# A change to a kernel

A Trainium2 kernel in raw Bass. Each change is traced through the code before it is run; then its result is given, and at the end why.

## The inputs

From the reference program:

~~~python
D_MODEL = 1024
BATCH = 1
SEQ = 128
DEPTH = 2
DEC_BATCH = 1
DEC_SEQ = 256
PAST_LEN = 128
GRID_W = 64
HEAD_DIM = 64
DIFF_HEADS = 4
GQA_HEADS = 8
GQA_KV_HEADS = 2
GQA_GROUP = GQA_HEADS // GQA_KV_HEADS
DIFF_WIDTH = DIFF_HEADS * 2 * HEAD_DIM
GQA_WIDTH = GQA_HEADS * HEAD_DIM
KV_WIDTH = GQA_KV_HEADS * HEAD_DIM
MIX_WIDTH = DIFF_WIDTH + GQA_WIDTH
IN_COLS = 3 * DIFF_WIDTH + GQA_WIDTH + 2 * KV_WIDTH
IN_SPLITS = (DIFF_WIDTH, 2 * DIFF_WIDTH, 3 * DIFF_WIDTH,
             3 * DIFF_WIDTH + GQA_WIDTH, 3 * DIFF_WIDTH + GQA_WIDTH + KV_WIDTH)
D_FF = 2816
N_EXPERTS = 8
TOP_K = 2
N_DENSE = (DEPTH + 1) // 2
N_MOE = DEPTH // 2
Q_BLOCK = 128
ROPE_THETA = 10000.0
EPS = 1e-6
DEEPNORM_ALPHA = (2 * DEPTH) ** 0.25
DEEPNORM_BETA = (8 * DEPTH) ** -0.25
kernel_name = "hybrid_diffusion_diffattn_gqa_moe_step"
~~~

The reference program's inputs, by name, type and shape:

~~~text
x_prompt: float32 [1, 128, 1024]
x_sample: float32 [1, 256, 1024]
cache_a_k: float32 [1, 2, 128, 4, 2, 64]
cache_a_v: float32 [1, 2, 128, 4, 128]
cache_b_k: float32 [1, 2, 128, 2, 64]
cache_b_v: float32 [1, 2, 128, 2, 64]
c: float32 [1, 1024]
c_ctx: float32 [1024]
w_ada: float32 [2, 1024, 6144]
b_ada: float32 [2, 6144]
w_in: float32 [2, 1024, 2304]
w_out: float32 [2, 1024, 1024]
diff_lambda: float32 [2, 4, 64]
diff_subln: float32 [2, 128]
qk_norm_gain: float32 [2, 2, 64]
ln_gain: float32 [2, 2, 1024]
ln_bias: float32 [2, 2, 1024]
w_ffn_gate: float32 [1, 1024, 2816]
w_ffn_up: float32 [1, 1024, 2816]
w_ffn_down: float32 [1, 2816, 1024]
w_router: float32 [1, 1024, 8]
w_moe_gate: float32 [1, 8, 1024, 2816]
w_moe_up: float32 [1, 8, 1024, 2816]
w_moe_down: float32 [1, 8, 2816, 1024]
~~~

## The kernel

This version passes the check below. Parts that the changes do not touch are left out, as marked.

~~~python
import math
from contextlib import ExitStack
import numpy as np
import concourse.bass as bass
from concourse import mybir
F32 = mybir.dt.float32
F32R = mybir.dt.float32r
I32 = mybir.dt.int32
ALU = mybir.AluOpType
ACT = mybir.ActivationFunctionType
AX = mybir.AxisListType.X
P = 128
D = 1024
KD = D // P
# ... lines 15 to 25 left out
NCH = F // FC
# ... lines 27 to 31 left out
TOKENS = NT * P
# ... lines 33 to 42 left out
C_ID, C_UP, C_ONES = 0, 128, 256
# ... lines 44 to 63 left out
LOADS = 4
# ... lines 65 to 67 left out
STEPS = 33
HELD = 4
# ... lines 70 to 77 left out
RESTS = 22
# ... lines 79 to 83 left out
def blocks_of(groups, tail, partner):
# ... lines 85 to 87 left out
    if partner:
        out.append((partner, WIDEST, 2 * groups + (tail > 0), 1))
    return out
def steps_of(blocks, paired):
    out = []
    for n, (at, sc, role) in enumerate(supers_of(paired)):
# ... lines 94 to 99 left out
        out += first + small + halves[0][len(first):] + [q for half in halves[1:] for q in half]
    return out
def is_split(ng):
    return ng in (1, 2)
# ... lines 104 to 176 left out
VARIANTS = SINGLES + [(groups, tail, partner) for groups in (1, 2) for tail in range(3) for partner in (1, 2)]
# ... lines 178 to 216 left out
def build(nc, x_prompt, x_sample, cache_a_k, cache_a_v, cache_b_k, cache_b_v, c, c_ctx, w_ada,
# ... lines 218 to 221 left out
    with ctx:
# ... lines 223 to 228 left out
        def sem(name):
            return ctx.enter_context(nc.semaphore(name))
# ... lines 231 to 252 left out
        hT, hT_parts = sb_two("hT", [P, KD, TOKENS])
# ... lines 254 to 266 left out
        lam_exp = sb("lam_exp", [P, 2])
# ... lines 268 to 335 left out
        hT_hi = o_parts[:, :, :].rearrange("p i d -> p (i d)")[:, 0:2 * D].rearrange("p (k t) -> p k t", k=KD)
# ... lines 337 to 341 left out
        mixed_end = hT[:, :, :].rearrange("p k t -> p (k t)")[:, 0:D]
# ... lines 343 to 345 left out
        before = small[:, 7 * NE * NE:8 * NE * NE].rearrange("p (a e) -> p a e", a=NE)
# ... lines 347 to 353 left out
        y_sb = qkv_flat[:, 4096:4096 + HELD * D].rearrange("p (b d) -> p b d", b=HELD)
        y_ctx, y_cond = y_sb, hT[:, :, :].rearrange("p k t -> p (k t)").rearrange("p (b d) -> p b d", b=3)
# ... lines 356 to 361 left out
        ps = ctx.enter_context(nc.psum_tensor("ps", [P, 8, 512], F32))
        ident = cst[:, C_ID:C_ID + P]
# ... lines 364 to 405 left out
        hidT_mm = sem("hidT_mm")
        hidT_copied = sem("hidT_copied")
        hidT_rest = sem("hidT_rest")
# ... lines 409 to 423 left out
        sched_ready = sem("sched_ready")
        hTok_mm = sem("hTok_mm")
        hTok_copied = sem("hTok_copied")
        slots_ready = sem("slots_ready")
        pick_ready = sem("pick_ready")
        table_cleared = sem("table_cleared")
        rows_scattered = sem("rows_scattered")
        x_stored = sem("x_stored")
        x_back = sem("x_back")
        rows_landed = sem("rows_landed")
        base_turned = sem("base_turned")
# ... lines 435 to 441 stand in the diff
        d_freed = sem("d_freed")
        y_mm = sem("y_mm")
        y_act = sem("y_act")
        y_dve = sem("y_dve")
        folded = sem("folded")
        hT_hi_ready = sem("hT_hi_ready")
        hT_lo_ready = sem("hT_lo_ready")
        sub_hi = sem("sub_hi")
        sub_lo = sem("sub_lo")
        sub_used = sem("sub_used")
        raw_down = sem("raw_down")
# ... lines 453 to 470 left out
        DENSE = NT * NCH
# ... lines 472 to 522 left out
        def parts_at(s):
            return [3] if s == 1 else [4, 5] if s == 2 else [s + 3] if s + 3 < DENSE else []
        def expert_loop(eng, at_top, run):
# ... lines 526 to 530 left out
            ahead = []
            last = len(VARIANTS) - 1
            with nc.body(f"{name}_top", valid_engines=on):
                t = nc.snap(count, min_val=0, max_val=NE - 1)
                variant = eng.value_load(sched[0:1, bass.ds(t + T_KIND, 1)], min_val=0, max_val=last)
                def hint(lo, hi):
                    if lo == hi:
                        ahead.append(eng.mark_branch_hint_location())
# ... lines 539 to 547 left out
                for k in tested[:-1]:
                    eng.br_eq(variant, k, on_true=f"{name}_size{k}", on_false=f"{name}_not{k}").branch_hint(ahead[k])
                    nc.switch_bb(f"{name}_not{k}")
                eng.br(f"{name}_size{tested[-1]}").branch_hint(ahead[tested[-1]])
            for k, (ng, tail, partner) in enumerate(VARIANTS):
                with nc.body(f"{name}_size{k}", valid_engines=on):
                    back = eng.mark_branch_hint_location()
                    top = NE - 2 if partner else NE - 1
                    run(nc.snap(count, min_val=0, max_val=top), ng, tail, partner)
                    nc.regs_alu(count, count, 2 if partner else 1, op=ALU.add)
# ... lines 558 to 563 left out
        def _(sp):
# ... lines 565 to 600 left out
            def freed(t, pos):
# ... lines 602 to 604 left out
                elif pos == GRANULES - 1:
                    sp.wait_ge(y_mm, t * HELD + HELD)
# ... lines 607 to 619 left out
            sp.wait_ge(sched_ready, 1)
# ... lines 621 to 639 left out
        def _(pool):
# ... lines 641 to 713 left out
            pool.wait_ge(rest_turned, NE)
# ... lines 715 to 740 left out
        def _(act):
            def copy_ada_row(l, j):
# ... lines 743 to 752 left out
                act.activation(dst, ps[:, piece_bank(l, j), :], ACT.Copy).then_inc(ada_row_copied, 1)
            def split_proj_weight(l, h):
# ... lines 755 to 765 left out
                act.activation(hi, value, ACT.Copy).then_inc(weight_hi, 1)
            def split_ffn_weight(q):
# ... lines 768 to 778 left out
                act.activation(hi, value, ACT.Copy).then_inc(weight_hi, 1)
# ... lines 780 to 784 left out
            def modulate_tile(l, i):
# ... lines 786 to 789 left out
                for kc in range(KD):
                    src = ps[:, 2 * i + kc // 4, P * (kc % 4):P * (kc % 4) + P]
                    ins = act.activation(hT[:, kc, P * i:P * i + P], src, ACT.Identity, bias=mod[:, 2 * s, kc, cd:cd + 1],
# ... lines 793 to 795 left out
                act.activation(hi[:, :, P * i:P * i + P], hT[:, :, P * i:P * i + P], ACT.Copy).then_inc(input_hi, 1)
            def modulate(l, which):
                h = l
                hi = None if which else proj_in_hi
                for kc in range(KD):
                    if kc % 2:
                        if hi is not None:
                            act.wait_ge(hT_dve, 4 * h + kc // 2 + 1)
                            act.activation(hi[:, kc, :], hT[:, kc, :], ACT.Copy).then_inc(input_hi, 1)
# ... lines 805 to 808 left out
                    act.activation(hT[:, kc, 0:P], ps[:, b, 0:P], ACT.Identity,
                                   bias=mod[:, 2 * which, kc, 0:1], scale=mod[:, 2 * which + 1, kc, 0:1])
                    act.activation(hT[:, kc, P:TOKENS], ps[:, b, P:TOKENS], ACT.Identity,
                                   bias=mod[:, 2 * which, kc, 1:2],
                                   scale=mod[:, 2 * which + 1, kc, 1:2]).then_inc(hT_act, 1)
                    if hi is not None:
                        act.wait_ge(hT_act, 4 * h + kc // 2 + 1)
                        act.activation(hi[:, kc, :], hT[:, kc, :], ACT.Copy).then_inc(input_hi, 1)
            def copy_qkv(l, place):
                n = ORDER[place]
                c0, w = PIECE_COLS[n]
                for i in range(NT):
# ... lines 821 to 826 left out
                    act.activation(dst, src, ACT.Copy).then_inc(qkv_copied, 1)
            def copy_qt(l, gs):
                for g in gs:
# ... lines 830 to 836 left out
                    act.activation(dst, ps[:, 4 + g % 4, 0:P * m].rearrange("p (h t) -> p h t", h=m),
                                   ACT.Copy).then_inc(qt_copied, 1)
# ... lines 839 to 850 left out
            def copy_pT(l, v):
# ... lines 852 to 858 left out
                act.activation(pT[:, v % 2, cc, 0:nk], ps[:, 4 + cc, 0:nk], ACT.Copy).then_inc(pT_act, 1)
            def copy_second_gate(l):
                for k in range(12, 16):
# ... lines 862 to 865 left out
                    act.activation(gate[:, k4 % 2, 512 * (k4 // 2):512 * (k4 // 2) + 512],
                                   ps[:, 6 + k % 2 if l else k4, :], ACT.Copy).then_inc(ada_exp_copied, 1)
            def copy_hiddenT(s, k, w):
                act.wait_ge(hidT_mm, s + 1)
                dst = (hidT_hi if w == FC else hidT)[:, k % 2, :, :].rearrange("p f t -> p (f t)")[:, 0:w]
                act.activation(dst, ps[:, 6 + k % 2, 0:w], ACT.Copy).then_inc(hidT_copied, 1)
            def silu(s, k, w):
                act.wait_ge(gu_mm, s + 1)
                act.activation(sil[:, k % 2, 0:w], ps[:, 6 + k % 2, 0:w], ACT.Silu).then_inc(sil_ready, 1)
            act.wait_ge(cond_loaded, 32)
            act.wait_ge(pads_cleared, 2)
            act.activation(cond[:, :, 0:2], cond_raw[:, :, :].rearrange("p a k -> p k a"), ACT.Silu).then_inc(silu_done, 1)
            for l in range(DEPTH):
# ... lines 879 to 891 left out
                act.activation(lam_exp[:, :], lam_sum[:, :], ACT.Exp).then_inc(lam_exps, 1)
# ... lines 893 to 912 left out
                for i in range(NT):
                    for hf in range(2):
                        act.wait_ge(oT_mm, 6 * l + 2 * i + hf + 1)
                        act.activation(proj_in_hi[:, 4 * hf:4 * hf + 4, P * i:P * i + P],
                                       ps[:, 2 * i + hf, :].rearrange("p (k t) -> p k t", k=4),
                                       ACT.Copy).then_inc(input_hi, 1)
# ... lines 919 to 927 left out
                else:
                    silu(0, 0, FC)
                    split_ffn_weight(2)
                    for s in range(1, DENSE + 1):
# ... lines 932 to 936 left out
                        if s < DENSE:
                            silu(s, s, FC)
                        if s == DENSE - 1:
# ... lines 940 to 945 left out
            for n, k in enumerate(HALF_ORDER):
                act.wait_ge(hTok_mm, n + 1)
                act.activation(h_rows[:, k // 2, 512 * (k % 2):512 * (k % 2) + 512], ps[:, 1 + k, :],
                               ACT.Copy).then_inc(hTok_copied, 1)
# ... lines 950 to 952 left out
            def load_row_block(at, tall, p0, i):
                act.dma_start(x[p0:p0 + tall, i, :], h_table[at, :]).then_inc(rows_landed, 16)
# ... lines 955 to 961 left out
            def base_columns(n):
                act.wait_ge(base_turned, n)
                act.activation(hT[:, 0:4, 0:P], ps[:, 6, :].rearrange("p (k t) -> p k t", k=4), ACT.Copy).then_inc(base_act, 1)
# ... lines 965 to 967 left out
            act.wait_ge(xT_mm, 16).then_inc(rows_landed, 16)
            load_row_block(slice(P, 2 * P), P, 0, 1)
            load_row_block(slice(2 * P, TOKENS), P, 0, 2)
            act.wait_ge(xT_mm, 16).then_inc(rows_landed, 16)
            act.wait_ge(rows_cleared, 16 * -(-ROWS_MAX // P))
            act.wait_ge(sched_ready, 1).then_inc(rows_out, STORES)
            act.wait_ge(sched_ready, 1).then_inc(y_act, HELD)
            def expert(t, ng, tail, partner):
                turns = 2 if partner else 1
                s0 = t * STEPS + DENSE
                blocks = blocks_of(ng, tail, partner)
                steps = steps_of(blocks, partner > 0)
                _, ends = ends_of(steps, blocks)
                def counted_to(k):
                    return 1 if k < len(steps) - 1 else 1 + turns * STEPS - len(steps)
                def silu_step(k):
                    _, _, sc, b, _ = steps[k]
                    rows, f = step_shape(sc, blocks[b][0])
                    act.wait_ge(gu_mm, s0 + (k + 1))
                    act.activation(hid_e[0:rows, k % 2, 0:f], ps[0:rows, 6 + k % 2, 0:f], ACT.Silu).then_inc(
                        sil_ready, counted_to(k))
                def copy_turned(k):
                    _, _, sc, b, _ = steps[k]
                    _, n = step_shape(sc, blocks[b][0])
                    dst = hidT_hi_e if k in in_parts else hidT_e
                    act.wait_ge(hidT_mm, s0 + (k + 1))
                    act.activation(dst[:, k % 2, 0:n], ps[:, 6 + k % 2, 0:n], ACT.Copy).then_inc(
                        hidT_copied, counted_to(k))
                in_parts = split_steps(steps, blocks) if is_split(ng) else []
                subs = subs_of(steps, blocks)[0] if is_split(ng) else []
                seen = set()
                def split_high(i):
                    pos, raw = sub_view(ring, subs[i])
                    if pos not in seen:
                        seen.add(pos)
                        act.wait_ge(ring_landed[pos % GRANULES], t * 32 + 32 * (pos // GRANULES + 1))
                    if i == 0:
                        act.wait_ge(rows_out, t * STORES + STORES)
                    if i >= HI_SLOTS:
                        act.wait_ge(sub_used, t * SUBS + (i - HI_SLOTS + 1))
                    act.activation(hi_slots[i % HI_SLOTS].rearrange("p (q f) -> p q f", q=4), raw, ACT.Copy).then_inc(
                        sub_hi, 1 if i < len(subs) - 1 else 1 + turns * SUBS - len(subs))
                def subs_before(k):
                    return [i for i, sub in enumerate(subs) if sub[1] == k]
                if not subs:
                    act.wait_ge(sched_ready, 1).then_inc(sub_hi, turns * SUBS)
                if turns > (ng > 0):
                    act.wait_ge(sched_ready, 1).then_inc(hT_hi_ready, turns - (ng > 0))
                for i in subs_before(1):
                    split_high(i)
                for k in range(1 if ng else 0, len(steps) + 1):
                    if k:
                        copy_turned(k - 1)
                    if k < len(steps):
                        ahead = subs_before(k + 1)
                        early = ahead[:2] if len(ahead) > 2 else []
                        for i in early:
                            split_high(i)
                        silu_step(k)
                        if k == 2 and partner:
                            act.wait_ge(rest_turned, t + 1)
                            act.wait_ge(rows_landed, t * (16 * LOADS) + 16 * LOADS)
                            act.wait_ge(rest_turned, t + 1).then_inc(rows_landed, 16 * LOADS)
                            next_rows(t + turns)
                        elif k == 2:
                            with act.If(t < NE - 1):
                                act.wait_ge(rest_turned, t + 1)
                                act.wait_ge(rows_landed, t * (16 * LOADS) + 16 * LOADS)
                                next_rows(t + turns)
                        for i in ahead[len(early):]:
                            split_high(i)
                if partner:
                    act.wait_ge(base_turned, t + 2).then_inc(base_act, 1)
                    base_columns(t + turns + 1)
# ... lines 1042 to 1051 stand in the diff
                act.wait_ge(rows_out, t * STORES + STORES)
                for n, k in enumerate(sorted(ends)):
                    b = ends[k]
                    kind, _, bank, _ = blocks[b]
                    count = 1 if n < len(blocks) - 1 else turns * HELD - len(blocks) + 1
                    act.wait_ge(y_mm, y0 + (n + 1))
                    if kind == 0:
                        ins = act.activation(y_sb[:, b, 0:512], ps[:, bank, :], ACT.Copy)
                    elif kind == 2:
                        ins = act.activation(y_sb[0:64, b, 0:512], ps[0:64, bank, :], ACT.Copy)
                    else:
                        ins = act.activation(y_sb[0:32, b, 0:256], ps[0:32, bank, 0:256], ACT.Copy)
                    ins.then_inc(y_act, count)
                def store_rows():
                    act.wait_ge(y_act, t * HELD + HELD * (turns + 1))
                    act.wait_ge(y_dve, t * HELD + HELD * (turns + 1))
# ... lines 1068 to 1071 left out
                        act.dma_start(y_rows[bass.ds(row, tall), :], y_sb[0:tall, b, :]).then_inc(rows_out, 16)
                        left -= 16
                    if left:
                        act.wait_ge(y_act, t * HELD + HELD * (turns + 1)).then_inc(rows_out, left)
                if partner:
                    store_rows()
                else:
                    with act.If(t < NE - 1):
                        store_rows()
                    with act.If(t == NE - 1):
                        for b in range(len(blocks)):
                            act.wait_ge(pick_turned, b + 1)
# ... lines 1084 to 1101 stand in the diff
                act.activation(x[:, i, :], ps[:, 2 * i:2 * i + 2, :].rearrange("p a n -> p (a n)"), ACT.Identity,
                               bias=shift[:, i:i + 1], scale=rstd[:, i:i + 1]).then_inc(normed, 1)
        @block.vector
        def _(dve):
            chain = [0]
            n_rstd = [0]
            def link(ins):
                chain[0] += 1
                ins.then_inc(dve_step, 1)
                dve.wait_ge(dve_step, chain[0])
            def rstd_of(width, mean_scale, src, meanwhile=lambda: None):
                dve.tensor_scalar(var_in[:, 0:width], src, mean_scale, EPS, ALU.mult, ALU.add).then_inc(var_ready, 1)
# ... lines 1114 to 1137 left out
            def tile_rest(l, i):
                part = (slice(None), slice(None), slice(P * i, P * i + P))
                input_rest(hT_parts[part], hT[part], (proj_in_hi if l else ffn_in_hi)[part])
            def modulate(l, which):
# ... lines 1142 to 1144 left out
                for kc in range(1, KD, 2):
                    dve.wait_ge(xT_mm, 8 * h + kc + 1)
                    b = 4 + kc % 2
                    dve.tensor_scalar(hT[:, kc, 0:P], ps[:, b, 0:P], mod[:, 2 * which + 1, kc, 0:1],
                                      mod[:, 2 * which, kc, 0:1], ALU.mult, ALU.add)
                    dve.tensor_scalar(hT[:, kc, P:TOKENS], ps[:, b, P:TOKENS], mod[:, 2 * which + 1, kc, 1:2],
                                      mod[:, 2 * which, kc, 1:2], ALU.mult, ALU.add).then_inc(hT_dve, 1)
                    if hi is not None:
                        for q in ([0] if kc == 1 else [kc - 2, kc - 1]):
                            input_rest(hT_parts[:, q, :], hT[:, q, :], hi[:, q, :])
                if hi is not None:
                    input_rest(hT_parts[:, KD - 1, :], hT[:, KD - 1, :], hi[:, KD - 1, :])
# ... lines 1157 to 1194 left out
            def lam(l):
# ... lines 1196 to 1202 left out
                link(dve.tensor_tensor(neg_lam[:, :], lam_exp[:, 1:2], lam_exp[:, 0:1], ALU.subtract))
# ... lines 1204 to 1309 left out
            for l in range(DEPTH):
# ... lines 1311 to 1368 left out
                else:
                    ffn_mul(0, 0, FC)
                    weight_rest(*ffn_part(2))
                    for s in range(1, DENSE + 1):
                        if s:
                            dve.wait_ge(hidT_copied, s)
                            b = (s - 1) % 2
                            dve.tensor_tensor(hidT_lo[:, b, :, :],
                                              ps[:, 6 + b, 0:FC].rearrange("p (f t) -> p f t", f=2),
                                              hidT_hi[:, b, :, :].bitcast(F32), ALU.subtract).then_inc(hidT_rest, 1)
# ... lines 1379 to 1382 left out
                        if s == DENSE - 1:
                            dense_norm([0])
                        if s < DENSE:
# ... lines 1386 to 1415 left out
            def base_columns(n):
                dve.wait_ge(base_turned, n)
                dve.tensor_copy(hT[:, 4:8, 0:P], ps[:, 7, :].rearrange("p (k t) -> p k t", k=4)).then_inc(base_dve, 1)
# ... lines 1419 to 1521 left out
            dve.tensor_copy(sched[:, :], table_f[:, :, :].rearrange("p a n -> p (a n)")).then_inc(sched_ready, 1)
# ... lines 1523 to 1540 left out
            dve.wait_ge(sched_ready, 1).then_inc(y_dve, HELD)
# ... lines 1542 to 1548 left out
            def fold(m):
                i, late = divmod(m, 2)
                dve.wait_ge(x_back, 16)
                dve.wait_ge(early_landed[m], 16)
                dve.scalar_tensor_tensor(out=early_rows, in0=early_rows,
                                         scalar=gate_late[:, i:i + 1] if late else row_gate[:, 0, i:i + 1],
                                         in1=gate[:, min(i, 1), :], op0=ALU.mult, op1=ALU.mult).then_inc(folded, 1)
                dve.wait_ge(folded, 2 * m + 1)
                dve.scalar_tensor_tensor(out=x[:, i, :], in0=x[:, i, :], scalar=1.0 if late else ALPHA, in1=early_rows,
                                         op0=ALU.mult, op1=ALU.add).then_inc(folded, 1)
            def picks_by_token(blocks):
                dve.wait_ge(hidT_copied, DENSE + NE * STEPS)
# ... lines 1561 to 1568 left out
            def gated_rows(blocks):
                dve.wait_ge(y_act, HELD * (NE + 1))
                dve.wait_ge(y_dve, HELD * (NE + 1))
# ... lines 1572 to 1576 left out
            def expert(t, ng, tail, partner):
                turns = 2 if partner else 1
                s0 = t * STEPS + DENSE
                blocks = blocks_of(ng, tail, partner)
                steps = steps_of(blocks, partner > 0)
                _, ends = ends_of(steps, blocks)
                in_parts = split_steps(steps, blocks) if is_split(ng) else []
                subs = subs_of(steps, blocks)[0] if is_split(ng) else []
                raw_gate_up, raw_downs, _ = raw_steps(steps, blocks)
                waited = set()
                def split_low(i):
                    _, raw = sub_view(ring, subs[i])
                    low = part_view(ring_parts, subs[i])
                    kind, _, n, _, _, _, _ = subs[i]
                    if (kind, n) not in waited:
                        waited.add((kind, n))
                        if kind == "gu" and n in raw_gate_up:
                            dve.wait_ge(gu_mm, s0 + (raw_gate_up[n] + 1))
                        if kind == "d" and n in raw_downs:
                            dve.wait_ge(raw_down, t * RAWS + (raw_downs[n] + 1))
                    dve.wait_ge(sub_hi, t * SUBS + (i + 1))
                    dve.tensor_tensor(low, raw, hi_slots[i % HI_SLOTS].rearrange("p (q f) -> p q f", q=4).bitcast(F32),
                                      ALU.subtract).then_inc(
                                          sub_lo, 1 if i < len(subs) - 1 else 1 + turns * SUBS - len(subs))
                def subs_before(k):
                    return [i for i, sub in enumerate(subs) if sub[1] == k]
                def turned_rest(k):
                    n = step_shape(steps[k][2], 0)[1]
                    dve.wait_ge(hidT_copied, s0 + (k + 1))
                    dve.tensor_tensor(hidT_lo_e[k % 2][:, 0:n], ps[:, 6 + k % 2, 0:n],
                                      hidT_hi_e[:, k % 2, 0:n].bitcast(F32), ALU.subtract).then_inc(
                                          hidT_rest, 1 if k != in_parts[-1] else 1 + turns * RESTS - len(in_parts))
                if subs:
                    dve.wait_ge(hT_hi_ready, t + 1)
                    dve.wait_ge(gu_mm, s0 + 1)
                    dve.tensor_tensor(hT_parts[:, :, 0:P * ng], hT[:, :, 0:P * ng], hT_hi[:, :, 0:P * ng].bitcast(F32),
                                      ALU.subtract).then_inc(hT_lo_ready, turns)
                    for i in subs_before(1):
                        split_low(i)
                else:
                    dve.wait_ge(sched_ready, 1).then_inc(sub_lo, turns * SUBS)
                    dve.wait_ge(sched_ready, 1).then_inc(hidT_rest, turns * RESTS)
                    dve.wait_ge(sched_ready, 1).then_inc(hT_lo_ready, turns)
                for k, (_, _, sc, b, _) in enumerate(steps):
                    rows, f = step_shape(sc, blocks[b][0])
                    if k == 0 and ng:
                        continue
                    if k - 1 in in_parts:
                        turned_rest(k - 1)
                    ahead = subs_before(k + 1)
                    early = ahead[:2] if len(ahead) > 2 else []
                    for i in early:
                        split_low(i)
                    dve.wait_ge(sil_ready, s0 + (k + 1))
# ... lines 1631 to 1643 stand in the diff
                if partner:
                    dve.wait_ge(base_turned, t + 2).then_inc(base_dve, 1)
                    base_columns(t + turns + 1)
                else:
                    with dve.If(t < NE - 1):
                        base_columns(t + turns + 1)
                if partner:
                    dve.wait_ge(rest_turned, t + 2).then_inc(rest_dve, 1)
                if ng == 0:
                    dve.wait_ge(rest_turned, t + 1).then_inc(rest_dve, 1)
                y0 = t * HELD + HELD * (turns - 1)
                dve.wait_ge(rows_out, t * STORES + STORES)
                for n, k in enumerate(sorted(ends)):
                    b = ends[k]
                    kind, _, bank, _ = blocks[b]
                    count = 1 if n < len(blocks) - 1 else turns * HELD - len(blocks) + 1
                    dve.wait_ge(y_mm, y0 + (n + 1))
                    if kind == 0:
                        ins = dve.tensor_copy(y_sb[:, b, 512:1024], ps[:, bank + 1, :])
                    elif kind == 2:
                        ins = dve.tensor_copy(y_sb[0:64, b, 512:1024], ps[64:128, bank, :])
                    else:
                        for c in range(1, 4):
                            ins = dve.tensor_copy(y_sb[0:32, b, 256 * c:256 * c + 256],
                                                  ps[32 * c:32 * c + 32, bank, 0:256])
                    ins.then_inc(y_dve, count)
                if not partner:
                    with dve.If(t == NE - 1):
                        gated_rows(blocks)
# ... lines 1673 to 1681 stand in the diff
            expert_loop(dve, first_product, expert)
            def variance(n):
                i = LAST_ORDER[n]
                dve.wait_ge(token_mm, n + 1)
                for a in range(2):
                    ins = dve.bn_stats(stats[:, a, :], ps[:, 2 * i + a, :])
                link(ins)
                link(dve.bn_aggr(mv_end[:, i, :], stats[:, :, :]))
                dve.tensor_scalar(var_in[:, i:i + 1], mv_end[:, i, 1:2], 1.0, EPS, ALU.mult, ALU.add).then_inc(var_ready, 1)
            def shift_of(i):
                n_rstd[0] += 1
# ... lines 1693 to 1709 left out
        def _(pe):
            def ada_rows(l, j, k, chunks=range(KD)):
                a = 12 * l + j
                if chunks[0] == 0:
# ... lines 1714 to 1716 left out
                    elif l and j < 4:
                        pe.wait_ge(hidT_rest, DENSE)
# ... lines 1719 to 1729 left out
            def ada_expand(l, k):
# ... lines 1731 to 1736 left out
                else:
                    half, cd = k % 4 // 2, k % 2
                    if k < 8:
                        pe.wait_ge(ada_row_copied, 12 * l + 4 + half + 1)
                        row = ada_row[:, :]
                    else:
                        pe.wait_ge(ada_row_copied, 12 * l + 12)
                        row = gate2_rows[:, half, :]
# ... lines 1745 to 1749 left out
            def turn_x_tile(l, i):
# ... lines 1751 to 1753 left out
                for kc in range(KD):
                    ins = pe.transpose(ps[:, 2 * i + kc // 4, P * (kc % 4):P * (kc % 4) + P], x[:, i, P * kc:P * kc + P], ident)
                ins.then_inc(x_turned, 1)
            def turn_x(l, which):
# ... lines 1758 to 1761 left out
                for kc in range(KD):
                    if kc >= 2:
                        pe.wait_ge(hT_dve if kc % 2 else hT_act, 4 * h + kc // 2)
                    for i in range(NT):
                        ins = pe.transpose(ps[:, 4 + kc % 2, P * i:P * i + P], x[:, i, P * kc:P * kc + P], ident)
# ... lines 1767 to 1775 left out
            def logits(kc):
                for i in range(NT):
                    ins = pe.matmul(ps[:, i, 0:NE], hT[:, kc, P * i:P * i + P], w_rt[:, kc, :],
# ... lines 1779 to 1803 left out
            def project(l, n):
# ... lines 1805 to 1810 left out
                for half in range(2):
                    project_half(l, 2 * n + half, [(3 * n + i) % 4 for i in range(NT)],
                                 bank_free if half == 0 else lambda i: None, qkv_mm)
            def turn_qk(l, gs):
                for g in gs:
# ... lines 1816 to 1822 left out
                    for m in range(1 if n in (4, "cb") else 4):
# ... lines 1824 to 1827 left out
                        ins = pe.transpose(ps[:, 4 + g % 4, P * m:P * m + P], src, ident)
# ... lines 1829 to 1839 left out
            def turn_p(l, v):
# ... lines 1841 to 1846 left out
                for cc in range(1 if pr < 4 else 2):
                    for kb in range(1 if i == 0 else 3):
                        ins = pe.transpose(ps[:, 4 + cc, P * kb:P * kb + P],
                                           prob[:, v % 2, cc, P * kb:P * kb + P], ident)
# ... lines 1851 to 1872 left out
            def gate_up(s, half):
                ch, i = divmod(s, NT)
                _, lo, hi = ffn_part(3 * ch + half)
# ... lines 1876 to 1878 left out
                for q in range(4):
                    kc = 4 * half + q
                    ins = split_products(ps[:, 6 + s % 2, :], ffn_in_hi[:, kc, t], hT_parts[:, kc, t], hi[:, q, :],
                                         lo[:, q, :], kc == 0, kc == KD - 1)
                if half:
                    ins.then_inc(gu_mm, 1)
            def turn_hidden(s, k):
                pe.wait_ge(hid_ready, s + 1)
                for f in range(2):
                    ins = pe.transpose(ps[:, 6 + k % 2, P * f:P * f + P], hid[:, k % 2, P * f:P * f + P], ident)
                ins.then_inc(hidT_mm, 1)
            def down(s):
                ch, i = divmod(s, NT)
                lo, hi = [w.rearrange("p (f n) -> p f n", f=2) for w in ffn_part(3 * ch + 2)[1:]]
                pe.wait_ge(hidT_rest, s + 1)
# ... lines 1894 to 1901 left out
            for l in range(DEPTH):
# ... lines 1903 to 1938 left out
                for i in range(NT):
                    for hf in range(2):
                        for m in range(4):
                            ins = pe.transpose(ps[:, 2 * i + hf, P * m:P * m + P],
                                               o[:, i, P * (4 * hf + m):P * (4 * hf + m) + P], ident)
# ... lines 1944 to 1963 left out
                if l == 0:
                    for s in range(DENSE + 1):
                        ch, i = divmod(s, NT)
                        if s < DENSE:
                            if i == 0:
                                pe.wait_ge(weight_lo, PROJ_HALVES + 3 * ch + 2)
                            if s >= 2:
                                pe.wait_ge(hidT_rest, s - 1)
# ... lines 1972 to 1982 left out
                        if s < DENSE:
                            gate_up(s, 1)
                        if s == DENSE - 1:
                            pe.wait_ge(bada_loaded, 32)
                            ada_rows(1, 0, first_gu[1])
                        if s == DENSE:
# ... lines 1989 to 2008 left out
            def turn_back(k):
                i, hf = divmod(k, 2)
                for m in range(4):
                    ins = pe.transpose(ps[:, 1 + k, P * m:P * m + P], hT[:, 4 * hf + m, P * i:P * i + P], ident)
# ... lines 2013 to 2018 left out
                    pe.matmul(ps[:, 0, 32 + NE * i:32 + NE * i + NE], cst[:, C_ONES:C_ONES + P], chosen[:, b, :],
                              start=(b == 0), stop=False)
                pe.matmul(ps[:, 0, 32 + NE * i:32 + NE * i + NE], cst[:, C_UP:C_UP + P], chosen[:, i, :],
                          start=(i == 0), stop=True)
            for i in range(NT):
                ins = pe.matmul(ps[:, 0, 64:64 + NE], cst[:, C_ONES:C_ONES + P], chosen[:, i, :],
                                start=(i == 0), stop=(i == NT - 1))
            ins.then_inc(prefix_mm, 1)
            for k in HALF_ORDER[3:]:
                turn_back(k)
            def turn_rows(i, banks):
# ... lines 2030 to 2035 stand in the diff
                for i in range(NT):
                    ins = pe.matmul(ps[:, 6 + kc // 4, P * (kc % 4):P * (kc % 4) + P], h_rows[:, i, P * kc:P * kc + P],
                                    first_pick[:, i, :], start=(i == 0), stop=(i == NT - 1))
            ins.then_inc(base_turned, 1)
            pe.wait_ge(sched_ready, 1)
            def expert(t, ng, tail, partner):
                turns = 2 if partner else 1
                s0 = t * STEPS + DENSE
                blocks = blocks_of(ng, tail, partner)
                steps = steps_of(blocks, partner > 0)
                starts, ends = ends_of(steps, blocks)
                seen = set()
                in_parts = split_steps(steps, blocks) if is_split(ng) else []
                subs, sub_at = subs_of(steps, blocks) if is_split(ng) else ([], {})
# ... lines 2050 to 2058 left out
                def last_in_parts(k):
                    return blocks[steps[k][3]][1] == P * (ng - 1)
                def gate_up_in_parts(k, half):
# ... lines 2062 to 2065 left out
                    for kc in range(4 * half, 4 * half + 4):
# ... lines 2067 to 2070 left out
                        t_hi, t_lo = hT_hi[:, kc, col:col + P], hT_parts[:, kc, col:col + P]
# ... lines 2072 to 2078 left out
                    if half:
                        ins.then_inc(gu_mm, counted_to(k))
                def down_in_parts(k):
                    n_super, _, sc, b, h = steps[k]
                    bank = blocks[b][2]
                    pe.wait_ge(hidT_rest, DENSE + t * RESTS + (in_parts.index(k) + 1))
# ... lines 2085 to 2103 left out
                    if sc == NSUPER - 1 and partner and last_in_parts(k):
                        ins.then_inc(y_mm, HELD)
                    elif k == max(ends):
                        ins.then_inc(y_mm, HELD)
# ... lines 2108 to 2117 left out
                def counted_to(k):
                    return 1 if k < len(steps) - 1 else 1 + turns * STEPS - len(steps)
                def gate_up_of(k, half):
# ... lines 2121 to 2125 left out
                    frees_first = k == 1 and half == 0 and ends_super(0)
                    bank = 6 + k % 2
                    for kc in range(4 * half, 4 * half + 4):
# ... lines 2129 to 2133 left out
                        if kind == 0:
                            ins = pe.matmul(ps[:, bank, :].rearrange("p (a f) -> p a f", a=2), hT[:, kc, col:col + P],
                                            wt[:, :, FC * h:FC * h + FC], start=st, stop=sp_)
                        elif kind == 2:
                            f = w // 2
                            for j in range(2):
                                ins = pe.matmul(ps[64 * j:64 * j + 64, bank, 0:2 * f].rearrange("p (a f) -> p a f", a=2),
                                                hT[:, kc, col:col + 64], wt[:, :, f * j:f * j + f],
                                                start=st, stop=sp_)
                                first = first or ins
                        else:
                            for j in range(w // P):
                                ins = pe.matmul(ps[32 * j:32 * j + 32, bank, 0:FC].rearrange("p (a f) -> p a f", a=2),
                                                hT[:, kc, col:col + 32], wt[:, :, P * j:P * j + P],
# ... lines 2148 to 2153 left out
                    if half:
                        ins.then_inc(gu_mm, counted_to(k))
                def turn_of(k):
                    _, _, sc, b, _ = steps[k]
                    _, f = step_shape(sc, blocks[b][0])
                    pe.wait_ge(hid_ready, s0 + (k + 1))
                    for q in range(f // P):
                        ins = pe.transpose(ps[:, 6 + k % 2, P * q:P * q + P], hid_e[:, k % 2, P * q:P * q + P], ident)
                    ins.then_inc(hidT_mm, counted_to(k))
                def down_of(k):
# ... lines 2164 to 2166 left out
                    pe.wait_ge(hidT_copied, s0 + (k + 1))
# ... lines 2168 to 2190 left out
                                                wt[:, 256 * n:256 * n + 256], start=st, stop=sp_)
                                if frees and f == fs[0] and n == 0:
                                    ins.then_inc(gu_freed, 1)
                        if r == 1 and sc < NSUPER - 1 and ends_granule(k, f // 2):
                            ins.then_inc(d_freed, 1)
                    if sc == NSUPER - 1 and n_super < len(supers_of(partner > 0)) - 1 and ends_granule(k, 0):
                        ins.then_inc(y_mm, HELD)
                    if in_parts and n_super in raw_downs and blocks[b][3] == 0 and (k or ng > 1):
                        done = raw_downs[n_super] if k else 0
                        ins.then_inc(raw_down, 1 if done < n_raw - 1 else 1 + turns * RAWS - n_raw)
                    if partner and k == max(ends):
# ... lines 2202 to 2210 stand in the diff
                    pe.wait_ge(base_dve, t + 1).then_inc(rest_turned, 1)
                if not in_parts:
                    pe.wait_ge(sched_ready, 1).then_inc(sub_used, turns * SUBS)
                if not in_parts or n_raw == 0:
                    pe.wait_ge(sched_ready, 1).then_inc(raw_down, turns * RAWS)
# ... lines 2216 to 2222 stand in the diff
                    if k == 0:
                        seen.update(gu_granule(0, 0, kc)[0] for kc in range(KD))
                        continue
                    if k in in_parts:
                        gate_up_in_parts(k, 0)
                    elif k < len(steps):
                        gate_up_of(k, 0)
                    if k:
                        turn_of(k - 1)
                    if k in in_parts:
                        gate_up_in_parts(k, 1)
                    elif k < len(steps):
                        gate_up_of(k, 1)
                    if k:
                        if k == 1:
# ... lines 2238 to 2253 stand in the diff
                            down_of(k - 1)
                if not partner:
                    with pe.If(t == NE - 1):
                        rows_of_tokens(blocks)
            def rows_of_tokens(blocks):
                for b in range(len(blocks)):
                    pe.wait_ge(pick_by_token, b + 1)
                    if b == 2:
                        pe.wait_ge(pick_by_slot, 1)
                    for i in range(NT):
                        ins = pe.transpose(ps[:, 6 + b % 2, P * i:P * i + P], by_token[:, P * i:P * i + P], ident)
                    ins.then_inc(pick_turned, 1)
                pe.wait_ge(y_act, HELD * (NE + 1))
                pe.wait_ge(y_dve, HELD * (NE + 1))
                for tiles in ((1, 2), (0,)):
                    for i in tiles:
                        for a in range(2):
                            pe.matmul(ps[:, 2 * i + a, :], ident, x[:, i, 512 * a:512 * a + 512], start=True, stop=False)
# ... lines 2272 to 2282 left out
            def first_step_small(t, kind):
                for kc in range(KD):
                    pos, r = gu_granule(0, 0, kc)
                    if r == 0:
                        pe.wait_ge(ring_landed[pos], t * 32 + 32)
                    wt = half_view(ring, pos, r).rearrange("p (a f) -> p a f", a=2)
                    tall = tail_tokens(kind)
                    f = FS * tall // P
                    for j in range(P // tall):
                        ins = pe.matmul(ps[tall * j:tall * j + tall, 6, 0:2 * f].rearrange("p (a f) -> p a f", a=2),
                                        hT[:, kc, 0:tall], wt[:, :, f * j:f * j + f], start=(kc == 0), stop=(kc == KD - 1))
                    if r == 1 and kc < KD - 1:
                        ins.then_inc(gu_freed, 1)
# ... lines 2296 to 2309 stand in the diff
                        wt = half_view(ring, pos, r).rearrange("p (a f) -> p a f", a=2)
                        ins = pe.matmul(ps[:, 6, :].rearrange("p (a f) -> p a f", a=2), hT[:, kc, 0:P], wt[:, :, 0:FC],
                                        start=(kc == 0), stop=(kc == KD - 1))
                    ins.then_inc(gu_mm, 1)
                with pe.If(variant < 1):
                    pe.wait_ge(base_act, t + 1)
                    pe.wait_ge(base_dve, t + 1)
                    first_step_small(t, 1)
                with pe.If(variant == 1):
                    pe.wait_ge(base_act, t + 1)
                    pe.wait_ge(base_dve, t + 1)
                    first_step_small(t, 2)
# ... lines 2322 to 2344 left out
~~~

## The check

Each version is built for the chip and then run in the instruction-level simulator with its race detector on. The run must end, and the outputs must be finite and agree with the reference within bounds. A version can fail by a data race, a semaphore race, a deadlock, NaN or inf, wrong values, a read of memory that it has not written, or a refusal by the build. The simulator fills memory that was never written with NaN and refuses most reads of bytes that still belong to an earlier tile.

## Change 1, to the kernel above

~~~diff
--- before.py
+++ after.py
@@ -435,7 +435,6 @@
         base_act = sem("base_act")
         base_dve = sem("base_dve")
         rest_turned = sem("rest_turned")
-        rest_act = sem("rest_act")
         rest_dve = sem("rest_dve")
         ring_landed = [sem(f"ring_landed{k}") for k in range(GRANULES)]
         gu_freed = sem("gu_freed")
@@ -1042,10 +1041,6 @@
                 else:
                     with act.If(t < NE - 1):
                         base_columns(t + turns + 1)
-                if partner:
-                    act.wait_ge(rest_turned, t + 2).then_inc(rest_act, 1)
-                if ng == 0:
-                    act.wait_ge(rest_turned, t + 1).then_inc(rest_act, 1)
                 rows = [act.value_load(sched[0:1, bass.ds(t + (T_ROW + role), 1)], min_val=0, max_val=ROWS_MAX)
                         for role in range(turns)]
                 y0 = t * HELD + HELD * (turns - 1)
@@ -1084,18 +1079,14 @@
                             act.activation(by_slot[:, b, :], ps[:, 6 + b % 2, 0:NT * P], ACT.Copy).then_inc(pick_by_slot, 1)
             def first_silu(t, variant):
                 with act.If(variant > 1):
-                    act.wait_ge(rest_turned, t + 1)
-                    for q in range(2):
-                        ins = act.activation(hT[:, 0:4, P + P * q:2 * P + P * q],
-                                             ps[:, 2 * q, :].rearrange("p (k t) -> p k t", k=4), ACT.Copy)
-                    ins.then_inc(rest_act, 1)
                     act.wait_ge(base_act, t + 1)
                     act.wait_ge(base_dve, t + 1)
-                    act.wait_ge(rest_act, t + 1)
-                    act.wait_ge(rest_dve, t + 1)
-                    act.activation(hT_hi, hT[:, :, 0:2 * P], ACT.Copy).then_inc(hT_hi_ready, 1)
+                    act.activation(hT_hi[:, :, 0:P], hT[:, :, 0:P], ACT.Copy)
                     act.wait_ge(gu_mm, t * STEPS + (DENSE + 1))
                     act.activation(hid_e[:, 0, 0:FC], ps[:, 6, 0:FC], ACT.Silu).then_inc(sil_ready, 1)
+                    act.wait_ge(rest_dve, t + 1)
+                    act.activation(hT_hi[:, :, P:2 * P], hT[:, :, P:2 * P], ACT.Copy).then_inc(hT_hi_ready, 1)
+            act.activation(lam_exp[:, 0:1], lam_exp[:, 0:1], ACT.Silu)
             expert_loop(act, first_silu, expert)
             for n, i in enumerate(LAST_ORDER):
                 act.wait_ge(shift_ready, n + 1)
@@ -1631,13 +1622,16 @@
                     dve.tensor_tensor(hid_e[0:rows, k % 2, 0:f], hid_e[0:rows, k % 2, 0:f],
                                       ps[0:rows, 6 + k % 2, f:2 * f], ALU.mult).then_inc(
                                           hid_ready, 1 if k < len(steps) - 1 else 1 + turns * STEPS - len(steps))
-                    for i in ahead[len(early):]:
+                    late = ahead[len(early):]
+                    for i in late[:1]:
+                        split_low(i)
+                    if k == len(steps) - 1 and k in in_parts:
+                        turned_rest(k)
+                    for i in late[1:]:
                         split_low(i)
                     if (ng > 0) <= k < 2 * NT + (ng > 0) and not partner:
                         with dve.If(t == NE - 1):
                             fold(k - (ng > 0))
-                if len(steps) - 1 in in_parts:
-                    turned_rest(len(steps) - 1)
                 if not partner:
                     with dve.If(t == NE - 1):
                         picks_by_token(blocks)
@@ -1673,9 +1667,10 @@
             def first_product(t, variant):
                 with dve.If(variant > 1):
                     dve.wait_ge(rest_turned, t + 1)
-                    for q in range(2):
-                        ins = dve.tensor_copy(hT[:, 4:8, P + P * q:2 * P + P * q],
-                                              ps[:, 2 * q + 1, :].rearrange("p (k t) -> p k t", k=4))
+                    for q in range(4):
+                        c = P + P * (q // 2)
+                        ins = dve.tensor_copy(hT[:, 4 * (q % 2):4 * (q % 2) + 4, c:c + P],
+                                              ps[:, q, :].rearrange("p (k t) -> p k t", k=4))
                     ins.then_inc(rest_dve, 1)
                     dve.wait_ge(sil_ready, t * STEPS + (DENSE + 1))
                     dve.tensor_tensor(hid_e[:, 0, 0:FC], hid_e[:, 0, 0:FC], ps[:, 6, FC:2 * FC], ALU.mult).then_inc(hid_ready, 1)
@@ -2030,6 +2025,11 @@
                 for kc in range(KD):
                     ins = pe.transpose(ps[:, banks[kc // 4], P * (kc % 4):P * (kc % 4) + P], x[:, i, P * kc:P * kc + P], ident)
                 return ins
+            def turn_half_rows(i, half):
+                for q in range(4):
+                    kc = 4 * half + q
+                    ins = pe.transpose(ps[:, 6 + half, P * q:P * q + P], x[:, i, P * kc:P * kc + P], ident)
+                return ins
             pe.wait_ge(hTok_copied, 6)
             pe.wait_ge(pick_ready, 1)
             for kc in range(KD):
@@ -2202,9 +2202,16 @@
                         ins.then_inc(y_mm, HELD)
                     elif k in ends and not partner and not in_parts:
                         ins.then_inc(y_mm, 1 if k < max(ends) else HELD - len(blocks) + 1)
+                def hidden_copied():
+                    pe.wait_ge(hidT_copied, s0 + turns * STEPS)
+                    if len(steps) - 1 in in_parts:
+                        pe.wait_ge(hidT_rest, DENSE + (t + turns) * RESTS)
                 def turn_next(n):
                     pe.wait_ge(rows_landed, (n + 1) * (16 * LOADS))
-                    turn_rows(0, (6, 7)).then_inc(base_turned, 1)
+                    spare = len(steps) % 2
+                    turn_half_rows(0, spare)
+                    hidden_copied()
+                    turn_half_rows(0, 1 - spare).then_inc(base_turned, 1)
                 if ng == 0:
                     pe.wait_ge(base_act, t + 1)
                     pe.wait_ge(base_dve, t + 1)
@@ -2216,7 +2223,6 @@
                 for k in range(len(steps) + 1):
                     if k == 1:
                         if ng:
-                            pe.wait_ge(rest_act, t + 1)
                             pe.wait_ge(rest_dve, t + 1)
                     if in_parts and k == in_parts[0]:
                         pe.wait_ge(hT_lo_ready, t + 1)
@@ -2238,16 +2244,14 @@
                             pe.wait_ge(y_act, t * HELD + HELD)
                             pe.wait_ge(y_dve, t * HELD + HELD)
                         if k == len(steps):
-                            pe.wait_ge(hidT_copied, s0 + turns * STEPS)
-                            if k - 1 in in_parts:
-                                pe.wait_ge(hidT_rest, DENSE + (t + turns) * RESTS)
                             if partner:
-                                pe.wait_ge(hidT_copied, s0 + turns * STEPS).then_inc(base_turned, 1)
-                                pe.wait_ge(hidT_copied, s0 + turns * STEPS).then_inc(rest_turned, 1)
+                                pe.wait_ge(sched_ready, 1).then_inc(base_turned, 1)
+                                pe.wait_ge(sched_ready, 1).then_inc(rest_turned, 1)
                                 turn_next(t + turns)
                             else:
                                 with pe.If(t < NE - 1):
                                     turn_next(t + turns)
+                                hidden_copied()
                         if k - 1 in in_parts:
                             down_in_parts(k - 1)
                         else:
@@ -2296,14 +2300,15 @@
                 ins.then_inc(gu_mm, 1)
             def first_step(t, variant):
                 with pe.If(variant > 1):
-                    pe.wait_ge(y_act, t * HELD + HELD)
-                    pe.wait_ge(y_dve, t * HELD + HELD)
-                    pe.wait_ge(rows_landed, t * (16 * LOADS) + 16 * LOADS)
-                    turn_rows(1, (0, 1))
-                    turn_rows(2, (2, 3)).then_inc(rest_turned, 1)
                     pe.wait_ge(base_act, t + 1)
                     pe.wait_ge(base_dve, t + 1)
                     for kc in range(KD):
+                        if kc == KD // 2:
+                            pe.wait_ge(y_act, t * HELD + HELD)
+                            pe.wait_ge(y_dve, t * HELD + HELD)
+                            pe.wait_ge(rows_landed, t * (16 * LOADS) + 16 * LOADS)
+                            turn_rows(1, (0, 1))
+                            turn_rows(2, (2, 3)).then_inc(rest_turned, 1)
                         pos, r = gu_granule(0, 0, kc)
                         if r == 0:
                             pe.wait_ge(ring_landed[pos], t * 32 + 32)
~~~

### Trace

**1. Hunks in order.**
- Semaphore `rest_act` is deleted.
- Act `expert`: its `rest_act` increments for `partner` and `ng == 0` go.
- Act `first_silu`: its copies of banks 0 and 2 into `hT` go. `hT_hi` is made in two halves, columns 0:P before the silu and P:2P after it and after `rest_dve`. A Silu on `lam_exp[:, 0:1]` in place is added before the loop.
- DVE `expert`: `turned_rest(len-1)` moves into the last trip, between the first late `split_low` and the others.
- DVE `first_product`: four copies, banks 0..3, into `hT` columns P:3P.
- PE: new `turn_half_rows`, banks 6 and 7. `turn_next` turns one half before `hidden_copied`, the other after.
- PE: the `rest_act` wait goes; the partner increments of `base_turned` and `rest_turned` hang on `sched_ready`; `hidden_copied()` follows the `If`.
- PE `first_step`: the transposes of tiles 1 and 2 move from before the matmuls to between kc 3 and kc 4.

**2. Are the four DVE copies the right map?** `turn_rows(1, (0, 1))` puts kc 0..3 of tile 1 in bank 0 and kc 4..7 in bank 1; tile 2 goes to banks 2 and 3. For q=0, c=P, rows 0:4, bank 0. q=1: c=P, rows 4:8, bank 1. q=2: c=2P, rows 0:4, bank 2. q=3: c=2P, rows 4:8, bank 3. All match. DVE reading PSUM into SBUF is legal, and each copy reads one bank.

**3. Who may still use those bytes of `hT`?** Expert t-1's gate/up matmuls read them. `rest_turned` t+1 comes from a transpose that PE issues later, and the Trainium skill's TensorE page says matmuls start and complete in program order. Act is another reader, through its copy of `hT[:, :, P:2P]`, which now stands after the step-0 silu and so is not covered by that `sil_ready`. DVE still waits for `sil_ready` of steps 1 and up in expert t-1, and those come from later Act instructions in a strict FIFO. By the write in expert t the read is finished.

**4. Who reads the new `hT` columns?** PE at `k == 1` keeps `pe.wait_ge(rest_dve, t + 1)` ahead of gate/up of step 1, and step 0 reads only columns 0:P. The same wait precedes any down product, so banks 0..3 are not overwritten while DVE reads them. Act waits for `rest_dve` t+1 before its second half. With Act no longer writing there, nothing is left for `rest_act` to guard.

**5. Does the `rest_dve` count still hold?** For `variant > 1` there is +1 in `first_product`, for `ng == 0` +1 in `expert`, and a partner adds +1 after `rest_turned` t+2. Start t=0 with a partner: 1, then 2; next t=2 waits for 3, which its own `first_product` gives. Partners occur only with groups 1 or 2, so there is no double count.

**6. Is `hT_hi[:, :, 0:P]` written too early?** Old guard: `rest_turned`. New guard: Act's own `base_act` t+1, which follows `base_turned` t+1. That increment is on PE's last next-row transpose at `k == len(steps)`, issued after every gate/up of expert t-1, so PE's reads of `hT_hi` are complete. DVE's subtraction from it preceded `hT_lo_ready`, which PE awaited. At t=0, could the storage `o_parts` still feed the scatter? Act itself issues the `h_table` loads before the loop, so the scatter has to be awaited on this queue; the aliases and the exact wait are left out.

**7. Is the split `hT_hi` complete when read?** `hT_hi_ready` is on the second activation. The first is earlier in the same FIFO, with the silu between. DVE reads all of `hT_hi` after `hT_hi_ready` t+1, and PE after `hT_lo_ready`. For columns 0:P the sources are `base_columns` of both engines, both awaited.

**8. Does `first_step` deadlock or corrupt bank 6?** kc 0..3 accumulate in bank 6 after `base_act` and `base_dve` t+1, so the turned columns there have been read. The transposes then write banks 0..3, behind `y_act` and `y_dve`. `first_mm` clears only the bank written, so bank 6's group survives and kc 4..7 add to it. `rows_landed` at 64(t+1) needs only what Act issued earlier, before the loop or in an earlier expert. Act waits for `gu_mm` before `rest_dve`; DVE waits for `rest_turned`, which precedes `gu_mm` on PE. No cycle.

**9. Is the spare bank really free in `turn_next`?** For len=33: spare=1, bank 7. The last step, 32, uses bank 6; step 31 uses bank 7. DVE's product of step 31 preceded `hid_ready`, Act's copy preceded `hidT_copied`, awaited by `down_of(31)`, or `hidT_rest` in parts. All these precede the loop trip k=33. For even len=28: spare=0, bank 6, while step 27 uses bank 7; same result. Half 0 lands in bank 6 and half 1 in bank 7, as `base_columns` reads them. The second half follows `hidden_copied`, and only it signals `base_turned`. Concurrent Act or DVE reads are of the other bank.

**10. Do the early partner increments release anything?** `base_turned` rises to t+2 before the copies finish. Its printed waiters at t+2 only pass tokens (`base_act`, `base_dve`) and then wait for t+3, on the real transposes. `rest_turned` at t+2 feeds only the `rest_dve` token. Pool's `rest_turned >= NE` cannot be met by it, since partner code always turns a further expert and `rows_of_tokens` exists only without a partner, so the last expert is single. Other waiters in left-out lines cannot be checked.

**11. Can the moved `turned_rest` block?** It waits for `hidT_copied` of len-1. Act first does every `split_high` of `subs_before(len)`, each perhaps awaiting `sub_used` of i-HI_SLOTS. Could that sub be one whose low now stands behind `turned_rest`? Such a sub has `sub[1] == len`, used by PE only in the last down, after `hidden_copied` both before and after the change; the passing order would then have hung on Act already. PE's `turn_of(len-1)` needs `hid_ready`, incremented just above by DVE. The order len-2, len-1 of `hidT_rest` is kept, and the final count is unchanged. The remaining lows then run and PE's last down gets them. No cycle.

**12. The added Silu.** `lam_exp` is wholly written by `act.activation(lam_exp[:, :], ..., ACT.Exp)`. DVE's last read in `lam` precedes `sched_ready`, which Act has awaited. The result is finite and no printed line reads it later. Legal in SBUF.

**13. Weighing.** No fault follows from the printed lines. The riskiest new access is PE's transpose into the spare bank before `hidden_copied`; the `hidT_copied`/`hidT_rest` wait in the down of step len-2 closes it. Second is the earlier write of `hT_hi` columns 0:P, closed by `base_act`. What remains is hidden aliasing or a hidden waiter. The forecast is a pass.

Verdict before the run: it passes the check (chance of passing: 84 in 100).

### Result

The version failed with a semaphore race.

~~~text
SemaphoreRace: DVE (I-54472) waits for semaphore $218 hT_hi_ready >= 2, which can be met by Activation (I-2278) (incremented it to 2) and also by Activation (I-7334) (incremented it to 3): on hardware the wait may pass after either.
~~~

## Trying a fix

The message says that DVE's wait `hT_hi_ready >= 2`, `t + 1` in `expert` for t=1, can be met by Activation I-2278, which brings the count to 2, and by Activation I-7334, which brings it to 3. I-2278 is the second-half `hT_hi` copy in `first_silu`; I-7334 is likely the extra increment of a partner variant, `act.wait_ge(sched_ready, 1).then_inc(hT_hi_ready, turns - (ng > 0))`, worth 2 - 1. `sched_ready` was met before the loop, and that wait does not await the copy's completion. Before the change the step-0 Silu stood between them; now the signalling copy is the last activation before the extra increment. The repair must put 3 after 2, so Act awaits `hT_hi_ready >= t + 1` there. With `ng == 0` there is no such copy, so that case stays. The printed `base_act` token follows a count already awaited.

~~~diff
--- before.py
+++ after.py
@@ -1011,4 +1011,6 @@
                 if not subs:
                     act.wait_ge(sched_ready, 1).then_inc(sub_hi, turns * SUBS)
+                if partner and ng:
+                    act.wait_ge(hT_hi_ready, t + 1)
                 if turns > (ng > 0):
                     act.wait_ge(sched_ready, 1).then_inc(hT_hi_ready, turns - (ng > 0))
~~~

The increment to 3 now follows a wait for 2 on Act, so it is ordered after the increment that DVE's wait counts. `t + 1` is reached by Act's own earlier copy, whose waits Act has already passed there, so no cycle arises. No count changes. The remaining risk is a second fault hidden by the first, perhaps around the early partner tokens or an alias in left-out lines; a pass is likely. Chance of passing: 85 in 100.

The patched version passed the check.

The run confirms that putting the extra increment behind `hT_hi_ready >= t + 1` ends the race; the patched version was not run on a chip. It is a cure that keeps the whole change. Activation's sequencer gives up running ahead of the second copy there. "The repair must put 3 after 2" is too strong: an order after DVE's wait would also serve, for instance beside the `base_act` token, behind `base_turned` t+2.

## Why change 1 failed

The rule: an increment that a `>=` wait did not count is safe when it is ordered after the wait or after the increments that the wait counted. The token had neither order.

What protected these lines before the change was DVE's `sil_ready` wait in `first_product`. The copy that signals `hT_hi_ready` stood ahead of that silu, so the copy was finished before DVE came to its wait.

A chip is at risk too (not run). The PSUM page of the Trainium skill says that a sequencer increment waits only for earlier instructions to be dispatched. The token could therefore complete the count while the copy is in flight, and with `ng == 2`, where DVE reads the columns P:2P too, DVE could subtract an unfinished `hT_hi`.

The trace in hindsight. Step 7 went wrong. It took "DVE reads all of `hT_hi` after `hT_hi_ready` t+1" as settled by the FIFO, and looked only at the two activations. It did not list the other printed increment of the same semaphore, the one by `turns - (ng > 0)` in `expert`, though step 10 examined tokens of just that form for `base_turned` and `rest_turned`, and step 5 counted them for `rest_dve`.

Two questions would have shown the fault from printed lines. What orders that increment after the copy's, or after DVE's wait? Only `sched_ready` stands before it, hence nothing. What protected the old order? DVE's `sil_ready` wait, which the moved increment no longer precedes. The patched version answers the first question with a wait on the copy's own count.

The queue order that step 7 cites holds between the two activations, but does not cover a sequencer token behind them. Step 7 is also loose in saying that DVE reads all of `hT_hi`: it reads columns `0:P * ng`. Step 13's "No fault follows from the printed lines" is false for the same reason: the copy, the token and DVE's wait are all printed.

To carry over. When a change moves a semaphore's increment later on its engine, past a signal that the waiter also awaits, list every other increment of that semaphore, filler tokens included, and check, for a `>=` wait, that each later one is ordered after the wait or after the increments that the wait counts.
